# Hybrid trunk: gated linear recurrence, S5 and gated output projections

A Trainium2 kernel in Tile, and a series of changes to it. Each change is traced through the code, then its result is given.

Every projection is three TensorE products of a high and a low float32r part, and many of them are arranged as a seven-product Strassen scheme in `strassen`. `Weights` streams 128 by 128 weight blocks from DRAM in the fixed order of `QUADS`, and each `W.next()` takes the next quad, so the code must consume quads in planned order. Elementwise work that prepares later operands lives in generators in `bg`, and each `tick()` emits one more step of each of them between matmul groups. Large operands share numbered SBUF pages, and per-row results pass through DRAM tiles such as `yl_d`, `ms_d` and `sgs_d`. Tile derives its dependencies from the order in which the code emits reads and writes, so the position of a step among the ticks decides what it reads.

## The inputs

The reference program's inputs, by name, type and shape:

~~~text
x: float32 [1, 1024, 1024]
p: float32 [1, 1, 1024, 256]
g_pre: float32 [1, 1024]
w_in: float32 [1, 1024, 5632]
s5_a_re: float32 [1, 32, 64]
s5_a_im: float32 [1, 32, 64]
s5_log_dt: float32 [1, 32]
s5_b_re: float32 [1, 32, 64, 16]
s5_b_im: float32 [1, 32, 64, 16]
s5_c_re: float32 [1, 32, 16, 64]
s5_c_im: float32 [1, 32, 16, 64]
s5_d: float32 [1, 512]
w_glu: float32 [1, 512, 1024]
w_bs: float32 [1, 512, 1024]
conv_w: float32 [1, 4, 1280]
conv_b: float32 [1, 1280]
lru_w_a: float32 [1, 10, 128, 128]
lru_b_a: float32 [1, 1280]
lru_w_x: float32 [1, 10, 128, 128]
lru_b_x: float32 [1, 1280]
lru_lambda: float32 [1, 1280]
w_bl: float32 [1, 1280, 1024]
w_out: float32 [1, 1024, 1024]
g_post: float32 [1, 1024]
w_ple: float32 [1, 256, 1024]
w_ple_gate: float32 [1, 1024, 1024]
~~~

## The kernel

This version passes the check below. Parts that the changes do not touch are left out, as marked.

~~~python
import math
from contextlib import ExitStack
import concourse.bass as bass
import concourse.tile as tile
from concourse import mybir
from concourse._compat import with_exitstack
from concourse.masks import make_identity
F32 = mybir.dt.float32
F32R = mybir.dt.float32r
I32 = mybir.dt.int32
AF = mybir.ActivationFunctionType
ALU = mybir.AluOpType
PSUM = bass.MemoryType.PSUM
DRAM = bass.MemoryType.DRAM
P = 128
NT = 1024
HT = 512
ND = 8
NS = 4
NL = 10
EPS = 1e-6
MAGIC = 12582912.0
# ... lines 23 to 25 left out
TWO_PI = (6.28125, 0.0019340515136718750, 1.2552365660667419e-06, -4.6957524e-10)
CPAR = (("g_pre", 8), ("g_post", 8), ("lam", 10), ("b_a", 10), ("b_x", 10), ("conv_b", 10), ("conv_w", 40))
SPAR = (("a_re", 16), ("a_im", 16), ("log_dt", 16), ("d_skip", 32),
        ("b_re", 256), ("b_im", 256), ("c_re", 256), ("c_im", 256))
PARTS = ("A11", "S2", "A12", "S3", "S1", "A22", "S4")
PARTS_EARLY_12 = ("A11", "S2", "A12", "S1", "S3", "S4", "A22")
def weight_plan():
    blocks, quads = [], []
    def chunk(names):
        first = len(blocks)
        blocks.extend(names)
        return (first, len(names))
    def cut(c):
        for o in range(0, c[1], 4):
            quads.append(("plain", c, o, min(4, c[1] - o)))
    def col(name, m, ks):
        return [(name, k, m) for k in ks]
    def plain(names):
        for o in range(0, len(names), 8):
            cut(chunk(names[o:o + 8]))
    def pairs(name, rows, nk, gates=None, parts=PARTS):
        h = nk // 2
        lo, hi = range(h), range(h, nk)
        c0 = chunk([b for ks in (lo, hi) for r in rows for b in col(name, r[0], ks)])
        c1 = chunk([b for ks in (lo, hi) for r in rows for b in col(name, r[1], ks)])
        for n, part in enumerate(parts):
            quads.append((part, c0, c1, 4))
            if n == 0 and gates is not None:
                plain([("w_a", gates, 0), ("w_x", gates, 0)])
    for m in range(0, ND, 2):
        plain(col("w_ple", m, range(2)) + col("w_ple", m + 1, range(2)))
    for m in range(NS):
        plain(col("w_in", m, range(ND)))
    for m in (36, 38, 40, 42, 28, 30, 32, 34, 4):
        pairs("w_in", [(m, m + 1)], ND)
    for m in range(NL):
        pairs("w_in", [(8 + m, 18 + m)], ND, m - 1 if m else None, PARTS_EARLY_12)
    pairs("w_in", [(6, 7)], ND, NL - 1)
    for d in range(ND):
        if d == 3:
            for js in ((0, 2), (1, 3)):
                pairs("w_glu", [(4 + j, j) for j in js], NS)
        if d == 0:
            for ks in (range(0, 4), range(4, 8), range(8, 10)):
                plain(col("w_bl", 0, ks) + col("w_bl", 1, ks))
        elif d > 1:
            for ks in (range(0, 8), range(8, 10)):
                plain(col("w_bl", d, ks))
    for d in range(0, ND, 4):
        pairs("w_bs", [(d, d + 1), (d + 2, d + 3)], NS)
    lo, hi = range(4), range(4, 8)
    for cs in ([chunk(col("w_out", m, ks) + col("w_out", m + 1, ks))
                for g in (0, 4) for ks in (lo, hi) for m in (g, g + 2)],
               [chunk(col("w_ple_gate", m, range(ND))) for m in range(ND)]):
        for _ in range(2):
            for c in cs:
                cut(c)
    return blocks, quads
BLOCKS, QUADS = weight_plan()
class Weights:
    RING = 6
    RAW = 4
    def __init__(self, ctx, tc, src):
        self.nc = tc.nc
        self.src = src
        self.rawp = ctx.enter_context(tc.tile_pool(name="wraw", bufs=self.RAW))
        self.tmp = ctx.enter_context(tc.tile_pool(name="wtmp", bufs=1))
        self.ring = ctx.enter_context(tc.tile_pool(name="wring", bufs=self.RING))
# ... lines 94 to 97 left out
        self.ready = []
        self.done = []
        self.sums = {}
        self.pos = 0
    def load(self, c):
        if c[1] == 2:
            t = self.tmp.tile([P, 2 * P], F32, tag="rawg", name=f"wraw{self.loads}")
        else:
            t = self.rawp.tile([P, 8 * P], F32, tag="raw", name=f"wraw{self.loads}")
        self.loads += 1
        self.nc.sync.dma_start(t[:, :c[1] * P], self.src[:, c[0] * P:(c[0] + c[1]) * P])
        return t
    def fetch(self, upto):
        while self.fetched <= min(upto, len(QUADS) - 1):
            q = QUADS[self.fetched]
            need = 2 if q[0] == "A11" else 1 if q[0] == "plain" and q[2] == 0 else 0
            small = need == 1 and q[1][1] == 2
            live = self.live[small] = [i for i in self.live[small] if i >= len(self.done)]
            if need + len(live) > (1 if small else self.RAW):
                return
            if need:
                last = self.fetched + (6 if need == 2 else 1 if q[1][1] > 4 else 0)
                last += need == 2 and self.fetched + 1 < len(QUADS) and QUADS[self.fetched + 1][0] == "plain"
                live += [last] * need
                self.raws[self.fetched] = [self.load(c) for c in q[1:1 + need]]
            elif q[0] == "plain":
                self.raws[self.fetched] = self.raws[self.fetched - 1]
            self.fetched += 1
    def sum(self, upto):
        G = self.nc.gpsimd
        while len(self.ready) <= min(upto, len(QUADS) - 1):
# ... lines 129 to 132 left out
            def add(name, a, b, op, into=None):
                if into is None:
                    s[name] = self.tmp.tile([P, HT], F32, tag=name, name=f"w{name}_{i}")
                else:
                    s[name] = s[into]
                G.tensor_tensor(s[name], s[a], s[b], op)
# ... lines 139 to 153 left out
    def make(self, upto):
        nc = self.nc
        while len(self.done) <= min(upto, len(QUADS) - 1):
            i = len(self.done)
            self.sum(i)
            src, n = self.ready[i]
            t = self.ring.tile([P, 2, 4, P], F32R, tag="q", name=f"wq{i}")
            hi = t[:, 0].rearrange("p b m -> p (b m)")[:, :n * P]
            lo = t[:, 1].rearrange("p b m -> p (b m)")[:, :n * P]
            nc.scalar.activation(hi, src, AF.Copy)
            nc.gpsimd.tensor_tensor(lo, src, hi.bitcast(F32), ALU.subtract)
            self.done.append(t)
    def next(self):
        self.make(self.pos)
        t = self.done[self.pos]
        n = QUADS[self.pos][3]
        self.pos += 1
        return [(t[:, 0, b, :], t[:, 1, b, :]) for b in range(n)]
    def ahead(self):
        n = self.pos + self.RING - 2
        self.make(n)
        self.fetch(n + 8)
        self.sum(n + 2)
# ... lines 177 to 186 left out
):
    nc = tc.nc
    V, S, G, T = nc.vector, nc.scalar, nc.gpsimd, nc.tensor
    const = ctx.enter_context(tc.tile_pool(name="const", bufs=1))
    dram = ctx.enter_context(tc.tile_pool(name="dram", bufs=1, space=DRAM))
    pp = ctx.enter_context(tc.tile_pool(name="pp", bufs=6, space=PSUM))
    px = ctx.enter_context(tc.tile_pool(name="px", bufs=2, space=PSUM))
    W = Weights(ctx, tc, w)
    pages = ctx.enter_context(tc.tile_pool(name="pages", bufs=1))
    page_pool = {i: pages for i in range(14)}
    def page(i, name, dt=F32R):
        return page_pool[i].tile([P, 2 * NT], dt, tag=f"pg{i}", name=name)
    ple_d = dram.tile([ND, P, NT], F32, name="ple_d")
    sgl_d = dram.tile([ND, P, NT], F32, name="sgl_d")
    sgs_d = dram.tile([ND, P, NT], F32, name="sgs_d")
    sil_d = dram.tile([NS, P, NT], F32, name="sil_d")
    ms_d = dram.tile([ND, P, NT], F32, name="ms_d")
    yl_d = dram.tile([NL, P, NT], F32, name="yl_d")
    u_d = dram.tile([NS, 8, 16, 8, P], F32, name="u_d")
    y_d = dram.tile([NS, 8, 16, 8, P], F32, name="y_d")
    def cst(shape, name, value=None, dt=F32):
        t = const.tile(shape, dt, name=name)
        if value is not None:
            V.memset(t, value)
        return t
# ... lines 212 to 215 left out
    cp_t = cst([P, sum(n for _, n in CPAR)], "cp_t")
    sp8 = cst([P, NL], "sp8")
    nsp8 = cst([P, NL], "nsp8")
    cp = {}
    o = 0
# ... lines 221 to 225 left out
    HALF = [slice(0, HT), slice(HT, NT)]
    def split(hi, lo, src, eng=None):
        S.activation(hi, src, AF.Copy)
        (eng or V).tensor_tensor(lo, src, hi.bitcast(F32), ALU.subtract)
    def three(ps, wb, xb, start, stop, more=False):
        (wh, wl), (xh, xl) = wb, xb
        T.matmul(ps, wh, xh, start=start, stop=False, skip_group_check=more)
        T.matmul(ps, wh, xl, start=False, stop=False, skip_group_check=more)
        T.matmul(ps, wl, xh, start=False, stop=stop, skip_group_check=more)
    def bank(name):
        return pp.tile([P, HT], F32, tag="pp", name=name)
    bg = []
    def tick():
        for g in list(bg):
            if next(g, bg) is bg:
                bg.remove(g)
    def drain():
        while bg:
            tick()
    def plain(nk, rhs, name, halves=(0, 1), wblocks=None):
        ps = {h: bank(f"ps_{name}_{h}") for h in halves}
        k = 0
        while k < nk:
            if wblocks is None:
                W.ahead()
            for wb in (wblocks or W.next()):
                for h in halves:
                    three(ps[h], wb, rhs(k, h), k == 0, k == nk - 1)
                k += 1
            if wblocks is None:
                tick()
        return ps
    def two(nk, rhs, name):
        ps = [[bank(f"ps_{name}{t}_{h}") for h in range(2)] for t in range(2)]
        for k0 in range(0, nk, 4):
            W.ahead()
            wb = W.next()
            if k0 + 4 <= nk:
                W.ahead()
                wb += W.next()
            n = len(wb) // 2
            for k in range(k0, k0 + n):
                for t in range(2):
                    for h in range(2):
                        three(ps[t][h], wb[t * n + k - k0], rhs(k, h), k == 0, k == nk - 1)
                tick()
        return ps
    def strassen(ops, kh, npr, pool, name, dest, done, early_12=False, post=lambda: None):
        rng = range(npr)
        def run(op, banks, start):
            W.ahead()
            q = W.next()
            for i in rng:
                for k in range(kh):
                    three(banks[i], q[i * kh + k], ops[op](k), start and k == 0, k == kh - 1, not start)
            tick()
        def banks(n):
            return [bank(f"{name}{n}{i}") for i in rng]
        xs = banks("X")
        run("B11", xs, True)
        u2 = pool if isinstance(pool, list) else [
            pool.tile([P, HT], F32, tag=f"u2{i}", name=f"{name}u2{i}", bufs=2 if npr == 1 else 1) for i in rng]
        for i in rng:
            S.activation(u2[i], xs[i], AF.Copy)
        post()
        ys = banks("Y")
        run("T2", ys, True)
        for i in rng:
            V.tensor_tensor(u2[i], u2[i], ys[i], ALU.add)
        post()
        run("B21", xs, False)
        for i in rng:
            done(i, "11", xs[i])
        post()
        mid = [("T3", banks("Z"), "21", "T4"), ("T1", banks("W"), "12", "B22")]
        if early_12:
            mid.reverse()
        c22 = [dest(i, "22") for i in rng]
        for n, (op, bs, _, _) in enumerate(mid):
            run(op, bs, True)
            for i in rng:
                V.tensor_tensor(c22[i], c22[i] if n else u2[i], bs[i], ALU.add)
                if n:
                    done(i, "22", c22[i])
            post()
        for n, (_, bs, which, op) in enumerate(mid):
            run(op, bs, False)
            for i in rng:
                c = dest(i, which)
                c = u2[i] if n and c is None else c
                V.tensor_tensor(c, u2[i], bs[i], ALU.add)
                done(i, which, c)
            post()
    def build_ops(q, ops, lo_eng):
        q11, q12, q21, q22 = q
        split(*ops["B11"], q11, lo_eng())
        split(*ops["B22"], q22, lo_eng())
        yield
        V.tensor_tensor(q11, q12, q11, ALU.subtract)
        V.tensor_tensor(q12, q22, q12, ALU.subtract)
        V.tensor_tensor(q22, q22, q11, ALU.subtract)
        split(*ops["T2"], q22, lo_eng())
        yield
        split(*ops["B21"], q21, lo_eng())
        V.tensor_tensor(q21, q21, q22, ALU.subtract)
        split(*ops["T3"], q12, lo_eng())
        yield
        split(*ops["T1"], q11, lo_eng())
        split(*ops["T4"], q21, lo_eng())
        yield
    def tok_rstd(pool, ssq, n, name, res, diag=None):
        nch = n // P
        ps = px.tile([P, HT], F32, tag="px", name=f"pst_{name}")
# ... lines 339 to 341 left out
        v = pool.tile([P, 4, ND], F32, tag="rs", name=f"rs_{name}")
# ... lines 343 to 350 left out
        if diag is None:
            diag = pool.tile([P, nch * P], F32, tag="diag", name=f"diag_{name}")
        diag = diag.rearrange("p (c t) -> p c t", c=nch)
        for h in range(n // HT):
            pb = px.tile([P, HT], F32, tag="px", name=f"psb_{name}_{h}")
# ... lines 356 to 359 left out
            for c in range(4):
                cc = 4 * h + c
                T.matmul(pb[:, c * P:(c + 1) * P], ones, diag[:, cc, :], start=True, stop=True)
            res.append(pb)
        yield
    def pexp(take, src, n, name):
        x0, kf, q, e, m1 = (take(n) for _ in range(5))
        si = take(n).bitcast(I32)
        V.tensor_scalar(x0, src, -87.3, 89.0, ALU.max, ALU.min)
        V.tensor_scalar(kf, x0, LOG2E, MAGIC, ALU.mult, ALU.add)
        V.tensor_scalar(kf, kf, MAGIC, None, ALU.subtract)
# ... lines 371 to 383 left out
        return e, m1
    def quarter(t):
        return t.rearrange("p (k n) -> p k n", n=HT)
    tc.swap_default_side()
    s5x = ExitStack()
    sk = s5x.enter_context(tc.tile_pool(name="sk", bufs=1))
    pctx = ExitStack()
    pro = pctx.enter_context(tc.tile_pool(name="pro", bufs=1))
    xt = pro.tile([P, ND, NT], F32, name="xt")
# ... lines 393 to 416 left out
    cc = sk.tile([P, 3, 256], F32, name="cc")
    bb = sk.tile([P, 2, 256], F32, name="bb")
    dd = sk.tile([16, 32, 16], F32, name="dd")
    r8 = sk.tile([P, 16], F32, name="r8")
    sinp = sk.tile([P, 128], F32, name="sinp")
    cosp = sk.tile([P, 128], F32, name="cosp")
    pw = sk.tile([P, 2, 9, 16], F32, name="pw")
    toep = sk.tile([P, 4, P], F32, name="toep")
# ... lines 425 to 427 left out
    def take(n):
        j = 0 if spo[0] + n <= 2 * NT else 1
        spo[j] += n
        assert spo[j] <= 2 * NT
        return sps[j][:, spo[j] - n:spo[j]]
# ... lines 433 to 439 left out
    def small(n, name):
        return take(n)
# ... lines 442 to 516 left out
    def g16(t):
        return t.rearrange("p (i c) -> p i c", i=16)
# ... lines 519 to 560 left out
    def hplain(k, h):
        hi, lo = hq[f"B{1 + k // 4}{1 + h}"]
        return hi[:, k % 4, :], lo[:, k % 4, :]
    for m in range(NS):
        ps = plain(ND, hplain, f"u{m}")
        for h in range(2):
            up = pro.tile([P, 8, 64], F32, tag=f"up{h}", name=f"up{h}_{m}")
# ... lines 568 to 574 left out
    def alt():
        cnt[0] += 1
        return G if cnt[0] % 3 == 0 else V
# ... lines 578 to 592 left out
    ev = s5x.enter_context(tc.tile_pool(name="ev", bufs=2))
    wk = s5x.enter_context(tc.tile_pool(name="wk", bufs=1))
# ... lines 595 to 598 left out
    def s5_table(hb):
        i0 = 2 * hb
        tt = wk.tile([P, 2, 2, P], F32, tag="tt", name=f"tt{hb}", bufs=2)
        s5["tt", hb] = tt
        sa = wk.tile([P, 2, 2, 64], F32, tag="sa", name=f"sa{hb}")
        sb = wk.tile([P, 2, 2, 64], F32, tag="sb", name=f"sb{hb}")
# ... lines 605 to 617 left out
    def powers(t, hb, sl):
        return t[:, sl, 2 * hb:2 * hb + 2].rearrange("p d i -> p i d").unsqueeze(3)
    def s5_out_weights(hb):
        i0 = 2 * hb
        ca_r, ca_i = (wk.tile([P, 2, 9, 16], F32, tag=f"ca_{n}", name=f"ca_{n}{hb}", bufs=2) for n in "ri")
        s5["ca", hb] = (ca_r, ca_i)
        t9 = wk.tile([P, 4, P], F32, tag="kt", name=f"t9_{hb}").rearrange("p g m -> p (g m)")[:, :288]
# ... lines 625 to 633 left out
    def s5_main(hb, table):
        b, i0, g0 = hb // 2, 2 * hb, 4 * (hb % 2)
        ta = wk.tile([P, 2, 2, P], F32, tag="ta", name=f"ta{hb}")
        tb = wk.tile([P, 2, 2, P], F32, tag="tb", name=f"tb{hb}")
        U = wk.tile([P, 4, P], F32, tag="U", name=f"U{hb}")
# ... lines 639 to 652 left out
        dec = wk.tile([P, 2, 2, P], F32, tag="dec", name=f"dec{hb}")
# ... lines 654 to 656 left out
        ps = px.tile([P, HT], F32, tag="px", name=f"pwin{hb}")
# ... lines 658 to 661 left out
        win = wk.tile([P, 2, 2, P], F32, tag="win", name=f"win{hb}")
        S.activation(win.rearrange("p r i n -> p (r i n)"), ps, AF.Copy)
        yield
        kt = wk.tile([P, 4, P], F32, tag="kt", name=f"kt{hb}")[:16]
        for g2 in range(2):
            ps = px.tile([P, HT], F32, tag="px", name=f"pkt{hb}_{g2}")
# ... lines 668 to 677 left out
        pin = px.tile([P, 2, 2, P], F32, tag="px", name=f"pin{hb}")
# ... lines 679 to 686 left out
        q = wk.tile([P, 2, 2, P], F32, tag="q", name=f"q{hb}")
# ... lines 688 to 707 left out
        ysb = wk.tile([P, 4, P], F32, tag="kt", name=f"ysb{hb}")
        for g2 in range(2):
            ps = px.tile([P, HT], F32, tag="px", name=f"py{hb}_{g2}")
# ... lines 711 to 723 left out
    def s5_all():
        for hb in range(8):
            table = s5_table(hb + 1) if hb < 7 else iter(())
            yield from s5_main(hb, table)
# ... lines 728 to 730 left out
    ET = mybir.EngineType
    ctx.enter_context(tc.manual_schedule(engines={ET.PE, ET.DVE, ET.Activation, ET.Pool}))
    def ev_tile(name):
        return ev.tile([P, HT], F32, tag="c", name=name, bufs=4)
    def light(wm, m, dst, silu, pool, tmp):
        def dest(i, which):
            return tmp(f"c{which}_{wm}")
        def done(i, which, c):
            row, h = m + int(which[0]) - 1, int(which[1]) - 1
            t = c
            if which == "11" or silu:
                t = tmp(f"sg{which}_{wm}")
            S.activation(t, c, AF.Sigmoid)
            if silu:
                V.tensor_tensor(t, t, c, ALU.mult)
            nc.sync.dma_start(dst[row][:, HALF[h]], t)
# ... lines 747 to 756 left out
    l1 = lctx.enter_context(tc.tile_pool(name="l1", bufs=1))
    def lru_pair(m):
        xp = l1.tile([P, NT + 3], F32, tag="xp", name=f"xp{m}")
        c = l1.tile([P, NT], F32, tag="c", name=f"c{m}", bufs=2)
        g = l1.tile([P, NT], F32, tag="g", name=f"g{m}", bufs=2)
        V.memset(xp[:, 0:3], 0.0)
        w_ = [conv_w[:, 4 * m + j:4 * m + j + 1] for j in range(4)]
        def taps(h, js):
            cs = c[:, HALF[h]]
            for j in js:
                xs = xp[:, h * HT + j:h * HT + j + HT]
                if j == 3:
                    V.tensor_scalar(cs, xs, w_[3], conv_b[:, m:m + 1], ALU.mult, ALU.add)
                else:
                    V.scalar_tensor_tensor(cs, xs, w_[j], cs, ALU.mult, ALU.add)
        def dest(i, which):
            if which == "12":
                return xp[:, 3 + HT:]
            return g[:, HALF[int(which[1]) - 1]]
        def done(i, which, v):
            if which == "11":
                S.activation(xp[:, 3:3 + HT], v, AF.Copy)
                bg.append(lru_rest(m, taps, c, g))
            elif which == "12":
                taps(1, (3, 0, 1, 2))
        strassen(hop, 4, 1, l1, f"R{m}", dest, done, True)
    def lru_rest(m, taps, c, g):
        taps(0, (3, 0))
# ... lines 785 to 787 left out
        chl = [l1.tile([P, 2, HT], F32R, tag=f"chl{h}", name=f"chl{m}{h}") for h in range(2)]
        split(chl[0][:, 0], chl[0][:, 1], c[:, HALF[0]])
        yield
        yield
        r = l1.tile([P, NT], F32, tag="r", name=f"r{m}")
        i = l1.tile([P, NT], F32, tag="i", name=f"i{m}")
        wb = W.next()
        def gates(h):
            for t, b, bias in ((r, wb[0], b_a), (i, wb[1], b_x)):
                ps = px.tile([P, HT], F32, tag="px", name=f"pg{m}{h}")
                three(ps, b, (chl[h][:, 0], chl[h][:, 1]), True, True)
                S.activation(t[:, HALF[h]], ps, AF.Sigmoid, bias=bias[:, m:m + 1])
        gates(0)
        split(chl[1][:, 0], chl[1][:, 1], c[:, HALF[1]])
        yield
        ta = l1.tile([P, NT], F32, tag="ta", name=f"lta{m}")
        sq = l1.tile([P, NT], F32, tag="sq", name=f"sq{m}")
# ... lines 805 to 816 left out
        S.activation(ta, ta, AF.Sqrt)
        V.tensor_tensor(i, i, ta, ALU.mult)
        V.tensor_tensor_scan(sq, r, i, 0.0, ALU.mult, ALU.add)
        for _ in range(3 if m < NL - 1 else 1):
            yield
        V.tensor_tensor(g, sq, g, ALU.mult)
        nc.sync.dma_start(yl_d[m], g)
    for m in range(NL):
        lru_pair(m)
    def op_pages(names, idx):
        t = {n: page(i, f"{names}{n}").rearrange("p (s k n) -> p s k n", s=2, k=2)
             for n, i in zip(("B11", "T2", "B21", "T3", "T1", "T4", "B22"), idx)}
        return t, {n: (lambda k, v=v: (v[:, 0, k, :], v[:, 1, k, :])) for n, v in t.items()}
    gops = {}
    gel = []
    def gel_load():
        for i in range(2):
            gel.append(page(i, f"gel{i}", F32).rearrange("p (k j c) -> p k j c", k=2, j=8))
        for b in range(NS):
            nc.sync.dma_start(gel[b // 2][:, b % 2], y_d[b].rearrange("g c j k -> (g c) j k"))
    yl = [None] * NL
    def yl_page(m):
        t = page(2 + m, f"yl{m}", F32).rearrange("p (s n) -> p s n", s=2)
        nc.sync.dma_start(t[:, 1], yl_d[m])
        yl[m] = t.bitcast(F32R)
        return t
    def yl_split(m, t):
        if m in (6, 8):
            S.activation(yl[m][:, 0], t[:, 1], AF.Copy)
        else:
            V.tensor_copy(yl[m][:, 0], t[:, 1])
        (G if m in (2,) else V).tensor_tensor(yl[m][:, 1], t[:, 1], t[:, 0], ALU.subtract)
    def yl_make():
        ts = []
        for pages_, splits in ((0, 0), (2, 0), (4, 0), (6, 1), (8, 2), (9, 3), (10, 4), (10, 7), (10, 8), (10, 10)):
            while len(ts) < pages_:
                ts.append(yl_page(len(ts)))
            if splits == 4:
                gel_load()
            while yl_done[0] < splits:
                yl_split(yl_done[0], ts[yl_done[0]])
                yl_done[0] += 1
            yield
    yl_done = [0]
    ylg = yl_make()
    bg.append(ylg)
    spare = []
    for tag, nb in (("xp", 1), ("c", 2)):
        t = l1.tile([P, NT + 3 if tag == "xp" else NT], F32, tag=tag, name=f"spare_{tag}", bufs=nb)
        spare += [t[:, HALF[0]], t[:, HALF[1]]]
    def spare_tile(name):
        spare.append(spare.pop(0))
        return spare[-1]
    light(6, 2, sil_d, True, l1, spare_tile)
    for gen in [g for g in bg if g is not ylg]:
        for _ in gen:
            pass
        bg.remove(gen)
    lctx.close()
    rp = ctx.enter_context(tc.tile_pool(name="rp", bufs=1))
    page_pool.update({i: rp for i in (14, 15, 16, 17, 18)})
    hctx = ExitStack()
    h2 = hctx.enter_context(tc.tile_pool(name="h2", bufs=1))
    def gel_build():
        while ylg in bg:
            yield
        gt, gop = op_pages("ge", range(12, 19))
        gops.update(gop)
        gq = [gel[a // 2][:, :, :, 64 * (a % 2):64 * (a % 2) + 64].rearrange("p k j c -> p k c j")
              for a in range(4)]
        yield from build_ops(
            gq, {n: [v[:, s].rearrange("p k (c j) -> p k c j", j=8) for s in range(2)] for n, v in gt.items()},
            lambda: V)
    def ylr(k, h):
        return yl[k][:, 0, HALF[h]], yl[k][:, 1, HALF[h]]
    def bl(ds):
        gs = {}
        for d in ds:
            for h in range(2):
                gs[d, h] = h2.tile([P, HT], F32, tag=f"g{d % 2}{h}", name=f"blg{d}{h}")
                nc.sync.dma_start(gs[d, h], sgl_d[d][:, HALF[h]])
        ps = two(NL, ylr, "bl") if len(ds) > 1 else [plain(NL, ylr, f"bl{ds[0]}")]
        for t, d in enumerate(ds):
            for h in range(2):
                V.tensor_tensor(gs[d, h], gs[d, h], ps[t][h], ALU.mult)
                nc.sync.dma_start(ms_d[d][:, HALF[h]], gs[d, h])
    bg.append(gel_build())
    bl((0, 1))
    bl((2,))
    drain()
    ysf = [page(i, f"ysf{i}", F32).rearrange("p (k n) -> p k n", k=2) for i in range(2)]
    for js, kk in (((0, 2), 0), ((1, 3), 1)):
        for i in range(2):
            nc.sync.dma_start(ysf[i][:, kk, :], sil_d[js[i]])
    et = quarter(page(11, "et", F32))
    ec = [h2.tile([P, HT], F32, tag=f"g0{i}", name=f"ec{i}") for i in range(2)]
    def glu(kk):
        def dest(i, which):
            return {"12": None, "22": ec[i], "21": et[:, 2 + i, :]}[which]
        def done(i, which, v):
            y = ysf[i][:, kk, HALF[int(which[1]) - 1]]
            if which[0] == "1":
                t = et[:, 2 + i, :]
                S.activation(t, v, AF.Sigmoid)
                V.tensor_tensor(y, y, t, ALU.mult)
            if which == "21":
                V.tensor_tensor(y, y, v, ALU.mult)
            elif which == "12":
                V.tensor_tensor(y, y, ec[i], ALU.mult)
        strassen(gops, 2, 2, [et[:, i, :] for i in range(2)], f"E{kk}", dest, done)
    glu(0)
    glu(1)
    yt, yop = op_pages("ys", range(12, 19))
    def ys_build():
        t = yl_page(NL - 1)
        yield
        yl_split(NL - 1, t)
        for kk in range(2):
            yield from build_ops([ysf[a // 2][:, kk, HALF[a % 2]] for a in range(4)],
                                 {n: [v[:, s, kk, :] for s in range(2)] for n, v in yt.items()}, lambda: V)
    bg.append(ys_build())
    for d in range(3, ND):
        bl((d,))
    drain()
    mpg = ((3, 4, 5, 6), (7, 8, 9, 10))
    def quads8(idx, name):
        t = [[quarter(page(idx[2 * s + q], f"{name}{s}{q}")) for q in range(2)] for s in range(2)]
        return lambda s, k: t[s][k // 4][:, k % 4, :]
    mt = [quads8(mpg[h], f"mg{h}") for h in range(2)]
    gsp = [quarter(page(i, f"gsp{i}", F32)) for i in (0, 11)]
    mlp = quarter(page(1, "mlp", F32))
    ftp = quarter(page(2, "ftp", F32))
    slot = [0, 0]
    todo, late, mls = [], [], []
    def prefetch():
        while len(mls) < min(len(todo), 3):
            _, _, row, h = todo[len(mls)]
            slot[1] += 1
            ml = mlp[:, slot[1] % 4, :]
            nc.sync.dma_start(ml, ms_d[row][:, HALF[h]])
            mls.append(ml)
    def merge(n):
        for _ in range(min(n, len(todo))):
            g, v, row, h = todo.pop(0)
            ml = mls.pop(0)
            prefetch()
            if v is not None:
                V.tensor_tensor(g, g, v, ALU.mult)
            (G if row % 4 == 1 else V).tensor_tensor(g, g, ml, ALU.add)
            S.activation(mt[h](0, row), g, AF.Copy)
            late.append((mt[h](1, row), g, mt[h](0, row).bitcast(F32)))
            if len(late) > 1:
                V.tensor_tensor(*late.pop(0), ALU.subtract)
    for d in range(0, ND, 4):
        def dest(i, which, d=d):
            return None if which == "12" else ftp[:, 2 * int(which[1]) - 2 + i, :]
        def done(i, which, v, d=d):
            row, h = d + 2 * i + int(which[0]) - 1, int(which[1]) - 1
            n = slot[0] = slot[0] + 1
            g = gsp[n // 4 % 2][:, n % 4, :]
            nc.sync.dma_start(g, sgs_d[row][:, HALF[h]])
            if which == "11":
                V.tensor_tensor(g, g, v, ALU.mult)
                v = None
            todo.append((g, v, row, h))
            prefetch()
        u2 = [h2.tile([P, HT], F32, tag=f"g{d // 4}{i}", name=f"Fu{i}{d}") for i in range(2)]
        strassen(yop, 2, 2, u2, f"F{d}", dest, done, post=lambda: merge(1 + len(todo) // 4))
    def merge_rest():
        while todo:
            merge(2)
            yield
        while late:
            V.tensor_tensor(*late.pop(0), ALU.subtract)
        load_x()
    bg.append(merge_rest())
    x1p = []
    def load_x():
        for i in (11, 12, 13, 14):
            x1p.append(page(i, f"x1{i}", F32).rearrange("p (k n) -> p k n", k=2))
        for k in range(ND):
            nc.sync.dma_start(x1p[k // 2][:, k % 2], x[k * P:(k + 1) * P, :])
    def x1(k, h):
        return x1p[k // 2][:, k % 2, HALF[h]]
    plp, sbp, sqp = (quarter(page(i, n, F32)) for i, n in ((0, "plp"), (1, "sbp"), (2, "sqp")))
    def out_half(h):
        mix = [quarter(page(15 + 2 * h + q, f"mix{h}{q}", F32)) for q in range(2)]
        ssq = sqp[:, h, :]
        bs = {}
        for n in range(2 * ND):
            q, m = n // 4 % 2, n // 8 * 4 + n % 4
            if not q:
                bs[m] = bank(f"ps_o{h}{m}")
            W.ahead()
            for b, wb in enumerate(W.next()):
                k = 4 * q + b
                three(bs[m], wb, (mt[h](0, k), mt[h](1, k)), k == 0, k == ND - 1)
            tick()
            if not q:
                continue
            ps = bs[m]
            S.activation(mix[m // 4][:, m % 4, :], ps, AF.Copy)
            if m == 0:
                S.activation(ssq, ps, AF.Square)
            else:
                sq = sqp[:, 2 + m % 2, :]
                S.activation(sq, ps, AF.Square)
                V.tensor_tensor(ssq, ssq, sq, ALU.add)
        return mix, ssq
    x1hl = {}
    def post_half(h, mix, ssq):
        out_ = []
        yield from tok_rstd(po, ssq, HT, f"post{h}", out_)
        rb = out_[0]
        x1hl[h] = hl = quads8(mpg[h], f"x1hl{h}")
        for k in range(ND):
            mk = mix[k // 4][:, k % 4, :]
            V.tensor_tensor(mk, mk, rb, ALU.mult)
            V.scalar_tensor_tensor(x1(k, h), mk, gpost[:, k:k + 1], x1(k, h), ALU.mult, ALU.add)
            split(hl(0, k), hl(1, k), x1(k, h))
            yield
    def gate_half(h, hl):
        for m in range(ND):
            pl = plp[:, m % 4, :]
            nc.sync.dma_start(pl, ple_d[m][:, HALF[h]])
            ps = plain(ND, lambda k, _: (hl(0, k), hl(1, k)), f"pg{h}{m}", (h,))[h]
            sb = sbp[:, m % 4, :]
            S.activation(sb, ps, AF.Sigmoid)
            V.tensor_tensor(sb, sb, pl, ALU.mult)
            V.tensor_tensor(sb, sb, x1(m, h), ALU.add)
            nc.sync.dma_start(out[m * P:(m + 1) * P, HALF[h]], sb)
    m0 = out_half(0)
    drain()
    hctx.close()
    po = ctx.enter_context(tc.tile_pool(name="po", bufs=1))
    bg.append(post_half(0, *m0))
    m1 = out_half(1)
    drain()
    bg.append(post_half(1, *m1))
    gate_half(0, x1hl[0])
    drain()
    gate_half(1, x1hl[1])
def kernel(**inputs):
# ... lines 1060 to 1063 left out
    def cols(v):
        return v.reshape(-1, P).T
    blocks = []
    for nm, k, m in BLOCKS:
        if nm in ("w_a", "w_x"):
            blocks.append(a["lru_" + nm][0, k])
        else:
            blocks.append(a[nm][0, k * P:(k + 1) * P, m * P:(m + 1) * P])
    def states(v):
        return v.reshape(16, P).T
    def chans(v):
        return v.reshape(16, P, 16).transpose(1, 0, 2).reshape(P, 256)
    v = {
# ... lines 1077 to 1081 left out
        "conv_b": cols(a["conv_b"][0]),
        "conv_w": a["conv_w"][0].reshape(4, NL, P).transpose(2, 1, 0).reshape(P, NL * 4),
        "a_re": states(a["s5_a_re"][0]),
        "a_im": states(a["s5_a_im"][0]),
        "log_dt": states(np.repeat(a["s5_log_dt"][0][:, None], 64, axis=1)),
        "d_skip": np.tile(a["s5_d"][0].reshape(32, 16).T, (8, 1)),
# ... lines 1088 to 1099 left out
    arrays = {n: np.ascontiguousarray(t) for n, t in arrays.items()}
    nc = bacc.Bacc("TRN2", target_bir_lowering=False, num_devices=1)
    aps = [
        nc.dram_tensor(n, t.shape, mybir.dt.from_np(t.dtype), kind="ExternalInput").ap()
        for n, t in arrays.items()
    ]
    aps.append(nc.dram_tensor("out_t", (NT, NT), F32, kind="ExternalOutput").ap())
# ... lines 1107 to 1111 left out
~~~

## The check

Each version is built for the chip and then run in the instruction-level simulator with its race detector on. The run must end, and the outputs must be finite and agree with the reference within bounds. A version can fail by a data race (a PSUM bank conflict among them), a semaphore race, a deadlock, NaN or inf, wrong values, a read of memory that it has not written, or a refusal by the build. The simulator fills memory that was never written with NaN and refuses most reads of bytes that still belong to an earlier tile. Tile gives a tile its slot at its first write; tiles of one tag take their slots in the order in which the code first writes them, while other ready work may be reordered; a deadlock over slots is found when the kernel is built.

## Change 1, to the kernel above

~~~diff
--- before.py
+++ after.py
@@ -62,7 +62,7 @@
         pairs("w_in", [(8 + m, 18 + m)], ND, m - 1 if m else None, PARTS_EARLY_12)
     pairs("w_in", [(6, 7)], ND, NL - 1)
     for d in range(ND):
-        if d == 3:
+        if d == 2:
             for js in ((0, 2), (1, 3)):
                 pairs("w_glu", [(4 + j, j) for j in js], NS)
         if d == 0:
@@ -841,17 +841,17 @@
         yl[m] = t.bitcast(F32R)
         return t
     def yl_split(m, t):
-        if m in (6, 8):
+        if m % 2:
             S.activation(yl[m][:, 0], t[:, 1], AF.Copy)
         else:
             V.tensor_copy(yl[m][:, 0], t[:, 1])
-        (G if m in (2,) else V).tensor_tensor(yl[m][:, 1], t[:, 1], t[:, 0], ALU.subtract)
+        (G if m % 3 == 2 else V).tensor_tensor(yl[m][:, 1], t[:, 1], t[:, 0], ALU.subtract)
     def yl_make():
         ts = []
-        for pages_, splits in ((0, 0), (2, 0), (4, 0), (6, 1), (8, 2), (9, 3), (10, 4), (10, 7), (10, 8), (10, 10)):
+        for pages_, splits in ((0, 0), (2, 0), (4, 0), (6, 0), (8, 1), (9, 2), (10, 3), (10, 5), (10, 7), (10, 9), (10, 10)):
             while len(ts) < pages_:
                 ts.append(yl_page(len(ts)))
-            if splits == 4:
+            if splits == 3:
                 gel_load()
             while yl_done[0] < splits:
                 yl_split(yl_done[0], ts[yl_done[0]])
@@ -902,7 +902,6 @@
                 nc.sync.dma_start(ms_d[d][:, HALF[h]], gs[d, h])
     bg.append(gel_build())
     bl((0, 1))
-    bl((2,))
     drain()
     ysf = [page(i, f"ysf{i}", F32).rearrange("p (k n) -> p k n", k=2) for i in range(2)]
     for js, kk in (((0, 2), 0), ((1, 3), 1)):
@@ -935,14 +934,17 @@
             yield from build_ops([ysf[a // 2][:, kk, HALF[a % 2]] for a in range(4)],
                                  {n: [v[:, s, kk, :] for s in range(2)] for n, v in yt.items()}, lambda: V)
     bg.append(ys_build())
-    for d in range(3, ND):
+    for d in range(2, ND):
         bl((d,))
     drain()
+    hctx.close()
     mpg = ((3, 4, 5, 6), (7, 8, 9, 10))
     def quads8(idx, name):
         t = [[quarter(page(idx[2 * s + q], f"{name}{s}{q}")) for q in range(2)] for s in range(2)]
         return lambda s, k: t[s][k // 4][:, k % 4, :]
     mt = [quads8(mpg[h], f"mg{h}") for h in range(2)]
+    fctx = ExitStack()
+    f1 = fctx.enter_context(tc.tile_pool(name="f1", bufs=1))
     gsp = [quarter(page(i, f"gsp{i}", F32)) for i in (0, 11)]
     mlp = quarter(page(1, "mlp", F32))
     ftp = quarter(page(2, "ftp", F32))
@@ -980,24 +982,18 @@
                 v = None
             todo.append((g, v, row, h))
             prefetch()
-        u2 = [h2.tile([P, HT], F32, tag=f"g{d // 4}{i}", name=f"Fu{i}{d}") for i in range(2)]
+        u2 = [f1.tile([P, HT], F32, tag=f"u{i}{d}", name=f"Fu{i}{d}") for i in range(2)]
         strassen(yop, 2, 2, u2, f"F{d}", dest, done, post=lambda: merge(1 + len(todo) // 4))
-    def merge_rest():
-        while todo:
-            merge(2)
-            yield
-        while late:
-            V.tensor_tensor(*late.pop(0), ALU.subtract)
-        load_x()
-    bg.append(merge_rest())
-    x1p = []
-    def load_x():
-        for i in (11, 12, 13, 14):
-            x1p.append(page(i, f"x1{i}", F32).rearrange("p (k n) -> p k n", k=2))
-        for k in range(ND):
-            nc.sync.dma_start(x1p[k // 2][:, k % 2], x[k * P:(k + 1) * P, :])
+    merge(len(todo))
+    while late:
+        V.tensor_tensor(*late.pop(0), ALU.subtract)
+    fctx.close()
+    x1p = [page(i, f"x1{i}", F32).rearrange("p (k n) -> p k n", k=2) for i in (11, 12, 13, 14)]
+    for k in range(ND):
+        nc.sync.dma_start(x1p[k // 2][:, k % 2], x[k * P:(k + 1) * P, :])
     def x1(k, h):
         return x1p[k // 2][:, k % 2, HALF[h]]
+    po = ctx.enter_context(tc.tile_pool(name="po", bufs=1))
     plp, sbp, sqp = (quarter(page(i, n, F32)) for i, n in ((0, "plp"), (1, "sbp"), (2, "sqp")))
     def out_half(h):
         mix = [quarter(page(15 + 2 * h + q, f"mix{h}{q}", F32)) for q in range(2)]
@@ -1045,11 +1041,7 @@
             V.tensor_tensor(sb, sb, pl, ALU.mult)
             V.tensor_tensor(sb, sb, x1(m, h), ALU.add)
             nc.sync.dma_start(out[m * P:(m + 1) * P, HALF[h]], sb)
-    m0 = out_half(0)
-    drain()
-    hctx.close()
-    po = ctx.enter_context(tc.tile_pool(name="po", bufs=1))
-    bg.append(post_half(0, *m0))
+    bg.append(post_half(0, *out_half(0)))
     m1 = out_half(1)
     drain()
     bg.append(post_half(1, *m1))
~~~

The change consumes the w_glu weights before bl((2,)), retimes yl_make, gives the last strassen pair its own pool f1, and empties todo and late before out_half instead of in the background. Two things are to be checked: whether yl_make emits yl_split(k) before bl((0, 1)) multiplies by yl[k], and whether h2, f1 and po open and close without touching bytes still in use.

`yl_make` takes one tuple per `tick`, and `strassen` ticks once in each of its seven `run` calls. The seven quads of the pair (6, 7) bring it to `(10, 3)`: ten pages loaded, `gel_load` emitted, rows 0 to 2 split. The page counts of those tuples are unchanged. `two` emits the products of k and then ticks, so k = 0, 1, 2, 3 and 4 find 3, 5, 7, 9 and 10 rows split, against k + 1 needed. `d == 2` puts the w_glu quads ahead of column 2, where `glu` takes them. Row 9, whose page `et` took, is reloaded and split in two ticks of `ys_build`, before the third quad of `bl((2,))` reads it.

`h2` closes after column 7 and `drain()`, with all its readers emitted. `f1` has four tags, so d = 4 leaves alone the `u2` tiles that d = 0 queued as "12" values. `merge(len(todo))` and the loop over `late` emit the last reads of the `u2` tiles and of the `gsp` quarters before `fctx.close()`, before `x1p` takes page 11 and before `po` opens.

Verdict: it passes the check.

Result: the version passed the check.

## Change 2, to the kernel above

~~~diff
--- before.py
+++ after.py
@@ -296,7 +296,6 @@
         run("B21", xs, False)
         for i in rng:
             done(i, "11", xs[i])
-        post()
         mid = [("T3", banks("Z"), "21", "T4"), ("T1", banks("W"), "12", "B22")]
         if early_12:
             mid.reverse()
@@ -307,7 +306,6 @@
                 V.tensor_tensor(c22[i], c22[i] if n else u2[i], bs[i], ALU.add)
                 if n:
                     done(i, "22", c22[i])
-            post()
         for n, (_, bs, which, op) in enumerate(mid):
             run(op, bs, False)
             for i in rng:
~~~

The change removes the two calls of post in strassen that follow the "11" results and each product in the first loop over mid, so merge runs less often. Two things are to be checked: whether every gsp quarter is free of todo and late entries when done loads a new row into it, and whether merge_rest finishes the half-0 rows of mt before out_half(0) reads them.

`done` numbers its rows 1 to 16, and `gsp` has eight quarters, so row n + 8 reloads the quarter of row n. Four `post` calls remain in each `strassen`. For d = 0 the first two find `todo` empty, the one after "21" merges 1 and 2, and the one after "12" merges 3 and 4. For d = 4 the first merges 5 and 6 and the second merges 7, leaving 7 in `late`, because each append pops its predecessor. Loads 9 to 14 therefore reuse quarters 1 to 6 after their subtractions. The call after "21" merges 8 and 9, which emits subtractions 7 and 8 before loads 15 and 16. The `ftp` values of 3 to 6 are also read before d = 4 rewrites them.

The last call merges 10 and 11, so 12 to 16 reach `merge_rest`. The half-0 rows of d = 4 are entries 9, 10, 13 and 14. The first tick of `out_half(0)` merges 12 and 13, and the second merges 14 and 15, popping 13 and 14. Rows 4 to 7 are first read at n = 4, after four ticks.

Verdict: it passes the check.

Result: the version passed the check.

## Change 3, on top of change 1

~~~diff
--- before.py
+++ after.py
@@ -268,9 +268,10 @@
                 for t in range(2):
                     for h in range(2):
                         three(ps[t][h], wb[t * n + k - k0], rhs(k, h), k == 0, k == nk - 1)
-                tick()
+                if k % 2:
+                    tick()
         return ps
-    def strassen(ops, kh, npr, pool, name, dest, done, early_12=False, post=lambda: None):
+    def strassen(ops, kh, npr, pool, name, dest, done, early_12=False):
         rng = range(npr)
         def run(op, banks, start):
             W.ahead()
@@ -287,16 +288,13 @@
             pool.tile([P, HT], F32, tag=f"u2{i}", name=f"{name}u2{i}", bufs=2 if npr == 1 else 1) for i in rng]
         for i in rng:
             S.activation(u2[i], xs[i], AF.Copy)
-        post()
         ys = banks("Y")
         run("T2", ys, True)
         for i in rng:
             V.tensor_tensor(u2[i], u2[i], ys[i], ALU.add)
-        post()
         run("B21", xs, False)
         for i in rng:
             done(i, "11", xs[i])
-        post()
         mid = [("T3", banks("Z"), "21", "T4"), ("T1", banks("W"), "12", "B22")]
         if early_12:
             mid.reverse()
@@ -307,7 +305,6 @@
                 V.tensor_tensor(c22[i], c22[i] if n else u2[i], bs[i], ALU.add)
                 if n:
                     done(i, "22", c22[i])
-            post()
         for n, (_, bs, which, op) in enumerate(mid):
             run(op, bs, False)
             for i in rng:
@@ -315,7 +312,6 @@
                 c = u2[i] if n and c is None else c
                 V.tensor_tensor(c, u2[i], bs[i], ALU.add)
                 done(i, which, c)
-            post()
     def build_ops(q, ops, lo_eng):
         q11, q12, q21, q22 = q
         split(*ops["B11"], q11, lo_eng())
@@ -841,17 +837,14 @@
         yl[m] = t.bitcast(F32R)
         return t
     def yl_split(m, t):
-        if m % 2:
-            S.activation(yl[m][:, 0], t[:, 1], AF.Copy)
-        else:
-            V.tensor_copy(yl[m][:, 0], t[:, 1])
+        S.activation(yl[m][:, 0], t[:, 1], AF.Copy)
         (G if m % 3 == 2 else V).tensor_tensor(yl[m][:, 1], t[:, 1], t[:, 0], ALU.subtract)
     def yl_make():
         ts = []
-        for pages_, splits in ((0, 0), (2, 0), (4, 0), (6, 0), (8, 1), (9, 2), (10, 3), (10, 5), (10, 7), (10, 9), (10, 10)):
+        for pages_, splits in ((0, 0), (2, 0), (4, 0), (6, 1), (8, 2), (9, 3), (10, 4), (10, 6), (10, 8), (10, 10)):
             while len(ts) < pages_:
                 ts.append(yl_page(len(ts)))
-            if splits == 3:
+            if splits == 4:
                 gel_load()
             while yl_done[0] < splits:
                 yl_split(yl_done[0], ts[yl_done[0]])
@@ -878,8 +871,6 @@
     hctx = ExitStack()
     h2 = hctx.enter_context(tc.tile_pool(name="h2", bufs=1))
     def gel_build():
-        while ylg in bg:
-            yield
         gt, gop = op_pages("ge", range(12, 19))
         gops.update(gop)
         gq = [gel[a // 2][:, :, :, 64 * (a % 2):64 * (a % 2) + 64].rearrange("p k j c -> p k c j")
@@ -945,48 +936,30 @@
     mt = [quads8(mpg[h], f"mg{h}") for h in range(2)]
     fctx = ExitStack()
     f1 = fctx.enter_context(tc.tile_pool(name="f1", bufs=1))
-    gsp = [quarter(page(i, f"gsp{i}", F32)) for i in (0, 11)]
+    gsp = quarter(page(0, "gsp", F32))
     mlp = quarter(page(1, "mlp", F32))
     ftp = quarter(page(2, "ftp", F32))
-    slot = [0, 0]
-    todo, late, mls = [], [], []
-    def prefetch():
-        while len(mls) < min(len(todo), 3):
-            _, _, row, h = todo[len(mls)]
-            slot[1] += 1
-            ml = mlp[:, slot[1] % 4, :]
-            nc.sync.dma_start(ml, ms_d[row][:, HALF[h]])
-            mls.append(ml)
-    def merge(n):
-        for _ in range(min(n, len(todo))):
-            g, v, row, h = todo.pop(0)
-            ml = mls.pop(0)
-            prefetch()
-            if v is not None:
-                V.tensor_tensor(g, g, v, ALU.mult)
-            (G if row % 4 == 1 else V).tensor_tensor(g, g, ml, ALU.add)
-            S.activation(mt[h](0, row), g, AF.Copy)
-            late.append((mt[h](1, row), g, mt[h](0, row).bitcast(F32)))
-            if len(late) > 1:
-                V.tensor_tensor(*late.pop(0), ALU.subtract)
+    slot = [0]
+    late = []
+    def flush(n):
+        while len(late) > n:
+            V.tensor_tensor(*late.pop(0), ALU.subtract)
     for d in range(0, ND, 4):
         def dest(i, which, d=d):
             return None if which == "12" else ftp[:, 2 * int(which[1]) - 2 + i, :]
         def done(i, which, v, d=d):
             row, h = d + 2 * i + int(which[0]) - 1, int(which[1]) - 1
             n = slot[0] = slot[0] + 1
-            g = gsp[n // 4 % 2][:, n % 4, :]
+            g, ml = gsp[:, n % 4, :], mlp[:, n % 4, :]
             nc.sync.dma_start(g, sgs_d[row][:, HALF[h]])
-            if which == "11":
-                V.tensor_tensor(g, g, v, ALU.mult)
-                v = None
-            todo.append((g, v, row, h))
-            prefetch()
-        u2 = [f1.tile([P, HT], F32, tag=f"u{i}{d}", name=f"Fu{i}{d}") for i in range(2)]
-        strassen(yop, 2, 2, u2, f"F{d}", dest, done, post=lambda: merge(1 + len(todo) // 4))
-    merge(len(todo))
-    while late:
-        V.tensor_tensor(*late.pop(0), ALU.subtract)
+            nc.sync.dma_start(ml, ms_d[row][:, HALF[h]])
+            V.tensor_tensor(g, g, v, ALU.mult)
+            (G if n % 4 == 1 else V).tensor_tensor(g, g, ml, ALU.add)
+            S.activation(mt[h](0, row), g, AF.Copy)
+            late.append((mt[h](1, row), g, mt[h](0, row).bitcast(F32)))
+            flush(1)
+        strassen(yop, 2, 2, f1, f"F{d}", dest, done)
+    flush(0)
     fctx.close()
     x1p = [page(i, f"x1{i}", F32).rearrange("p (k n) -> p k n", k=2) for i in (11, 12, 13, 14)]
     for k in range(ND):
~~~

The change halves the ticks in two, removes gel_build's wait for ylg, and replaces the todo queue with merging inside done through four quarters each of gsp and mlp. Two things are to be checked: whether yl_split and gel_load are emitted before two and gel_build use their results, and whether the subtraction held in late precedes the reload of its gsp quarter.

The seventh tuple of `yl_make` is `(10, 4)`, reached by the seven ticks of the pair (6, 7), so rows 0 to 3 are split and `gel_load` is emitted before `bl((0, 1))`. `two` now ticks after k = 1, 3, 5, 7 and 9. Products k = 0 and 1 find 4 rows split, k = 2 and 3 find 6, k = 4 and 5 find 8, and k = 6 onward find 10. `gel_build` first runs on the tick after k = 1, behind the `gel` loads, and the tick after k = 9 exhausts it before `glu(0)` uses `gops`.

`done` picks quarter `n % 4` of both `gsp` and `mlp`, so call n + 4 is the first to reload what call n used. The multiply, the add with `ml` and the copy to `mt` are emitted inside call n itself. `flush(1)` in call n + 1 emits the subtraction of n, three calls ahead of the reload. The "12" value in `u2` is also read at once, so the one slot of each `f1` tag is free for d = 4. `flush(0)` emits the last subtraction before `out_half`.

Verdict: it passes the check.

Result: the version passed the check.

## Change 4, on top of change 1

~~~diff
--- before.py
+++ after.py
@@ -945,23 +945,14 @@
     mt = [quads8(mpg[h], f"mg{h}") for h in range(2)]
     fctx = ExitStack()
     f1 = fctx.enter_context(tc.tile_pool(name="f1", bufs=1))
-    gsp = [quarter(page(i, f"gsp{i}", F32)) for i in (0, 11)]
+    gsp = quarter(page(0, "gsp", F32))
     mlp = quarter(page(1, "mlp", F32))
     ftp = quarter(page(2, "ftp", F32))
-    slot = [0, 0]
-    todo, late, mls = [], [], []
-    def prefetch():
-        while len(mls) < min(len(todo), 3):
-            _, _, row, h = todo[len(mls)]
-            slot[1] += 1
-            ml = mlp[:, slot[1] % 4, :]
-            nc.sync.dma_start(ml, ms_d[row][:, HALF[h]])
-            mls.append(ml)
+    slot = [0]
+    todo, late = [], []
     def merge(n):
         for _ in range(min(n, len(todo))):
-            g, v, row, h = todo.pop(0)
-            ml = mls.pop(0)
-            prefetch()
+            g, v, ml, row, h = todo.pop(0)
             if v is not None:
                 V.tensor_tensor(g, g, v, ALU.mult)
             (G if row % 4 == 1 else V).tensor_tensor(g, g, ml, ALU.add)
@@ -975,13 +966,13 @@
         def done(i, which, v, d=d):
             row, h = d + 2 * i + int(which[0]) - 1, int(which[1]) - 1
             n = slot[0] = slot[0] + 1
-            g = gsp[n // 4 % 2][:, n % 4, :]
+            g, ml = gsp[:, n % 4, :], mlp[:, n % 4, :]
             nc.sync.dma_start(g, sgs_d[row][:, HALF[h]])
+            nc.sync.dma_start(ml, ms_d[row][:, HALF[h]])
             if which == "11":
                 V.tensor_tensor(g, g, v, ALU.mult)
                 v = None
-            todo.append((g, v, row, h))
-            prefetch()
+            todo.append((g, v, ml, row, h))
         u2 = [f1.tile([P, HT], F32, tag=f"u{i}{d}", name=f"Fu{i}{d}") for i in range(2)]
         strassen(yop, 2, 2, u2, f"F{d}", dest, done, post=lambda: merge(1 + len(todo) // 4))
     merge(len(todo))
~~~

The change cuts gsp to one page, loads each ms_d row in done rather than through prefetch, and keeps the todo and late queues. Two things are to be checked: whether each subtraction waiting in late is emitted before done loads a new row into the gsp quarter it reads, and whether merge has read each mlp quarter before done refills it.

`done` uses quarter `n % 4` of the one `gsp` page, so call n + 4 reloads what entry n holds, while `merge` leaves the newest subtraction waiting in `late`. For d = 0, entries 1 and 2 are merged by the `post` calls after "11" and after the first product of `mid`, and 3 by the call after "22". Entries 5 and 6 thus find their quarters free. The call after "21" sees three entries, so `merge(1)` takes 4, pops subtraction 3, which frees the quarter of entry 7, and leaves 4 in `late`. Then "12" runs, and `done` for entry 8 issues its `sgs_d` load into quarter 0, which entry 4 still needs.

The next `post` merges 5 and only then emits subtraction 4. Tile orders that read after the load, so no race arises, but `mt[1](1, 3)` becomes the new `sgs_d` row minus the old high part. Entries 12 and 16 repeat this for row 7.

Each `mlp` quarter is read in time: 4 is merged before load 8, and 12 before load 16. The damaged rows 3 and 7 enter the sum of every `m` in `out_half(1)`, so half 1 of the output is wrong.

Verdict: it gives wrong values.

Result: the version gave wrong values.

~~~text
output 0 (1, 1024, 1024): relative error 4.610e-01 (under 2e-2 is asked for); farthest at (0, 546, 75): 3.5499842166900635 for -1.4911448955535889
~~~
